# A change to a kernel

A Trainium2 kernel in Tile for eight cores. Each change is traced through the code before it is run; then its result is given, and at the end why.

## The inputs

From the reference program:

~~~python
D_MODEL = 1024
BATCH = 1
SEQ = 1024
DEPTH = 2
CHUNK = 64
Q_BLOCK = 128
A_HEADS = 8
A_HEAD_DIM = 64
A_WIDTH = A_HEADS * A_HEAD_DIM
IDX_HEADS = 8
IDX_DIM = 64
TOPK_MAX = 256
B_WIDTH = 512
B_GROUPS = 8
SHORT_CONV = 3
C_WIDTH = 512
POOL_WINDOWS = (2, 4, 8, 16)
C_GROUPS = len(POOL_WINDOWS)
C_GROUP_DIM = C_WIDTH // C_GROUPS
D_HEADS = 8
D_NOPE = 64
D_ROPE = 32
D_V = 64
Q_LORA = 384
KV_LORA = 256
ROPE_BASE = 10000.0
D_FF = 2816
FFN_CONV = 3
LN_EPS = 1e-5
RMS_EPS = 1e-6
DN_ALPHA = (2 * DEPTH) ** 0.25
DN_BETA = (8 * DEPTH) ** -0.25
NEG = -1e30
EVEN_SIZES = (A_WIDTH, A_WIDTH, A_WIDTH, IDX_HEADS * IDX_DIM, IDX_DIM, IDX_HEADS,
              B_WIDTH, B_WIDTH, B_WIDTH)
EVEN_IN = sum(EVEN_SIZES)
EVEN_OUT = A_WIDTH + B_WIDTH
ODD_SIZES = (C_WIDTH, Q_LORA, KV_LORA, D_ROPE)
ODD_IN = sum(ODD_SIZES)
ODD_OUT = C_WIDTH + D_HEADS * D_V
N_EVEN = (DEPTH + 1) // 2
N_ODD = DEPTH // 2
kernel_name = "hybrid_streaming_dsa_shortconv_pool_mla"
~~~

## The kernel

This version passes the check below. Parts that the changes do not touch are left out, as marked.

~~~python
import numpy as np
import ml_dtypes
from concourse import mybir
import concourse.bass as bass
AF = mybir.ActivationFunctionType
OP = mybir.AluOpType
AX = mybir.AxisListType
BF = mybir.dt.bfloat16
F16 = mybir.dt.float16
F32 = mybir.dt.float32
I16 = mybir.dt.int16
G8 = [list(range(8))]
BF2, F162 = "bf16 over two banks", "fp16 over two banks"
ALL8 = ("core_a", "core_b", "hbm")
ALPHA = 4 ** 0.25
NEG = -1e30
LN_EPS = 1e-5
RMS_EPS = 1e-6
QS = 96 ** -0.5
def input_shard_spec():
    return {
        "c": (None, ALL8),
        "ada_w": (None, ALL8, None),
        "w_uq": (None, None, ALL8),
        "w_ukv": (None, None, ALL8),
    }
# ... lines 27 to 41 left out
    band = np.zeros((8, 128, 4, 128), np.float32)
    halo = np.zeros((8, 128, 4, 128), np.float32)
# ... lines 44 to 64 left out
def kernel(tc, ins, outs):
    nc = tc.nc
    V, A, P, T, SY = nc.vector, nc.scalar, nc.gpsimd, nc.tensor, nc.sync
    tabs = {n: nc.inline_tensor(a, name="tab_" + n) for n, a in _tables().items()}
    pid = nc.sync.partition_id()
    def tab(n):
        return tabs[n][bass.ds(pid, 1)].rearrange("o p ... -> (o p) ...")
    import contextlib
    es = contextlib.ExitStack()
    with es:
        es.enter_context(tc.manual_schedule())
        per = es.enter_context(tc.sbuf_pool(name="per", bufs=1))
        wk = es.enter_context(tc.sbuf_pool(name="wk", bufs=2))
# ... lines 78 to 80 left out
        def phase(name):
            phs.close()
            ph[0] = phs.enter_context(tc.sbuf_pool(name=name, bufs=1, reuse_waits="tile"))
        def W(shape, name):
            return wp.tile([128] + shape, BF, name=name, tag="W", bufs=11)
        phase("m0")
        pp = es.enter_context(tc.psum_pool(name="pp", bufs=1))
        dp = es.enter_context(tc.tile_pool(name="dr", bufs=1, space=bass.MemoryType.DRAM))
        cnt = [0]
        def big(dt=F32):
            cnt[0] += 1
            if dt in (BF2, F162):
                return pp.tile([128, 2048], BF if dt == BF2 else F16, name=f"big{cnt[0]}", tag="big", bufs=3)
            return pp.tile([128, 1024], dt, name=f"big{cnt[0]}", tag="big", bufs=3)
        def sm(shape=(128, 512), dt=F32):
            cnt[0] += 1
            return pp.tile(list(shape), dt, name=f"sm{cnt[0]}", tag="sm", bufs=2)
        def ptile(shape, dt, name):
            return per.tile(shape, dt, name=name)
        def mtile(shape, dt, name):
            return ph[0].tile(shape, dt, name=name)
        def mt2(shape, dt, tag, bufs=2):
            cnt[0] += 1
            return ph[0].tile(shape, dt, name=f"{tag}{cnt[0]}", tag=tag, bufs=bufs)
        def wtile(shape, dt, tag, bufs=2):
            cnt[0] += 1
            return wk.tile(shape, dt, name=f"{tag}{cnt[0]}", tag=tag, bufs=bufs)
        gate_on = [None]
        def gated(inst):
            gate_on[0] = inst
        def load(dst, src):
            d = SY.dma_start(out=dst, in_=src)
            if gate_on[0] is not None:
                tc.add_manual_dep(d.ins, gate_on[0].ins.name, mybir.DependencyInfo(mybir.DependencyClass.Sync, mybir.DependencyReason.DATA), reason="pace prefetch")
                gate_on[0] = None
            return d
        class Group:
            def __init__(self, outs_):
                self.es = contextlib.ExitStack()
                self.cc = self.es.enter_context(tc.collective(replica_groups=G8, shared_outs=outs_, sems=len(outs_)))
                self.n = 0
            def send(self, out_ap, in_ap, pat, mode):
                r = self.cc.sems[self.n]
                self.n += 1
                inc = self.cc.remote_dma_broadcast_einops(out_ap, in_ap, remote_sem=r, **{mode: pat})
                self.cc.wait_inc(r, inc, acquire=[out_ap])
            def close(self):
                self.es.close()
        AG = ("R p f -> S p R f", "repeat")
        A2A = ("R P S F -> S P R F", "rearrange")
        warm = ptile([128, 1], F32, "warm")
# ... lines 132 to 139 left out
        P.dma_start(out=eyeb[:], in_=tabs["eye"][:])
        eye = ptile([128, 128], F16, "eye")
# ... lines 142 to 144 left out
        x_h = wtile([2, 1024], BF, "row")
# ... lines 146 to 152 left out
        def load_small():
            for i, n in enumerate(("ln_mix_g", "ln_mix_b", "ln_ffn_g", "ln_ffn_b")):
                SY.dma_start(out=smB[16 * i:16 * i + 16], in_=ins[n].rearrange("l (b p) -> (l b) p", p=128))
            SY.dma_start(out=smB[64:68], in_=ins["pool_scale"].rearrange("l (b p) -> (l b) p", p=128))
            SY.dma_start(out=smB[68:71], in_=ins["q_norm_g"].rearrange("l (b p) -> (l b) p", p=128))
            SY.dma_start(out=smB[71:73], in_=ins["kv_norm_g"].rearrange("l (b p) -> (l b) p", p=128))
            SY.dma_start(out=smB[73:85], in_=ins["ev_conv_w"][0].rearrange("t (b p) -> (t b) p", p=128))
            for j in range(3):
                SY.dma_start(out=smB[85 + 12 * j:97 + 12 * j], in_=cw[:, bass.ds(fs_sy + 128 * j, 128)])
        wv = ins["ev_w_in"][0].rearrange("(k p) n -> p k n", p=128)
        wcols = {}
        def ld_win(a, b):
            t = W([8, b - a], f"win{a}")
            load(t[:], wv[:, :, a:b])
            wcols[a] = (t, b)
# ... lines 168 to 174 left out
        negd = mtile([128, 1024], F16, "negd")
        def ld_wout(src, name):
            sv_ = src.rearrange("(k p) n -> p k n", p=128)
            ts = []
            for hf in range(2):
                t = W([8, 512], f"{name}{hf}")
                load(t[:], sv_[:, :, hf * 512:(hf + 1) * 512])
                ts.append(t)
            return ts
        def wslice(k, col, ncol):
            a = max(c for c in wcols if c <= col)
            t, b = wcols[a]
            assert col + ncol <= b
            return t[:, k, col - a:col - a + ncol]
# ... lines 189 to 192 left out
        V.tensor_tensor(out=cond[:, 1:2], in0=cond32[:], in1=cond[:, 0:1], op=OP.subtract)
# ... lines 194 to 197 left out
        V.tensor_reduce(out=mpart[:], in_=mp[:], op=OP.add, axis=AX.X)
# ... lines 199 to 204 left out
        kT_f = kT[:].rearrange("p r b f -> p r (b f)")
        g0 = Group([mall[:], kiT_f, kT_f, vall[:], mall2[:]])
        g0.send(mall[:], mpart[:], *AG)
        ptA = sm((128, 96), BF)
        T.transpose(ptA[:], smA[:], eyeb[0:96, 0:96])
        adab = ptile([128, 96], F32, "adab")
        V.tensor_copy(adab[:], ptA[:])
        mod = ptile([128, 96], F32, "mod")
        px = [big(BF), big(BF)]
        pxo = lambda k: px[k // 4][:, (k % 4) * 128:(k % 4 + 1) * 128]
        for k in range(8):
            T.transpose(pxo(k), x_t[:, k * 128:(k + 1) * 128], eyeb[:])
        pxh = sm((128, 8, 2), BF)
        for k in range(8):
            T.transpose(pxh[:, k, :], x_h[:, k * 128:(k + 1) * 128], eyeb[0:2, 0:2])
        mred = V.tensor_reduce(out=mod[:, 0:16], in_=mall[:].rearrange("p r j -> p j r"), op=OP.add, axis=AX.X)
        V.tensor_tensor(out=mod[:, 0:16], in0=mod[:, 0:16], in1=adab[:, 0:16], op=OP.add)
        V.tensor_scalar(out=mod[:, 8:16], in0=mod[:, 8:16], scalar1=1.0, scalar2=None, op0=OP.add)
        gated(mred)
        load(adm[:], tab("adm"))
        load_small()
# ... lines 226 to 241 left out
        resid = ptile([128, 1024], F32, "resid")
        def evac(i, dst, src, scale=None):
            if i % 2 == 0:
                if scale is None:
                    A.activation(dst, src, AF.Copy)
                else:
                    A.activation(dst, src, AF.Copy, scale=scale)
            else:
                if scale is None:
                    V.tensor_copy(dst, src)
                else:
                    V.tensor_scalar(out=dst, in0=src, scalar1=scale, scalar2=None, op0=OP.mult)
        def projT(ps, col, ncol, n0=2, n1=130):
            for k in range(8):
                T.matmul(ps, wslice(k, col, ncol), hT0[:, k, n0:n1], start=(k == 0), stop=(k == 7))
        def projI(ps, col, ncol):
            for i, hx in enumerate((hT0[:, :, 2:130], hlo)):
                for k in range(8):
                    T.matmul(ps, wki[:, k, col:col + ncol], hx[:, k, :], start=(i + k == 0), stop=(i == 1 and k == 7))
# ... lines 261 to 285 left out
        V.tensor_tensor(out=qiT[:, 1], in0=pq4, in1=qiT[:, 0], op=OP.subtract)
# ... lines 287 to 291 left out
        V.tensor_scalar(out=wi[:], in0=pw[:], scalar1=float(8 ** -0.5 * 64 ** -0.5), scalar2=None, op0=OP.mult)
# ... lines 293 to 295 left out
        for h in range(8):
            pr = big()
            po = 64 * (h % 2)
            for hf in range(2):
                r4 = slice(4 * hf, 4 * hf + 4)
                ps = pr[:, hf * 512:(hf + 1) * 512]
                qh, ql = qiT[po:po + 64, 0, h // 2, :], qiT[po:po + 64, 1, h // 2, :]
                T.matmul(ps, qh, kiT[po:po + 64, r4, 0, :], start=True, stop=False)
                T.matmul(ps, qh, kiT[po:po + 64, r4, 1, :], start=False, stop=False)
                T.matmul(ps, ql, kiT[po:po + 64, r4, 0, :], start=False, stop=True)
            rel = mt2([128, 1024], F32, "rel")
            A.activation(rel[:], pr[:], AF.Relu)
            V.scalar_tensor_tensor(out=sc[:], in0=rel[:], scalar=wi[:, h:h + 1], in1=(adm if h == 0 else sc)[:], op0=OP.mult, op1=OP.add)
        ptB = sm((128, 128), BF)
        T.transpose(ptB[:], smB[:], eyeb[:])
        sv = ptile([128, 128], F32, "sv")
        V.tensor_copy(sv[:], ptB[:])
        kmine = mtile([128, 4, 128], F16, "kmine")
        pq = sm()
        for b in range(4):
            projT(pq[:, b * 128:(b + 1) * 128], 512 + 128 * b, 128)
        A.activation(kmine[:], pq[:].rearrange("p (b f) -> p b f", b=4), AF.Copy)
        g0.send(kT_f, kmine[:].rearrange("p b f -> p (b f)"), *AG)
        vmine = mtile([128, 512], F16, "vmine")
        pv = sm()
        for k in range(8):
            T.matmul(pv[:], hT0[:, k, 2:130], wslice(k, 1024, 512), start=(k == 0), stop=(k == 7))
# ... lines 323 to 326 left out
        V.tensor_scalar(out=srt[:], in0=scI, scalar1=31, scalar2=0x7FFFFFFF, op0=OP.arith_shift_right, op1=OP.bitwise_and)
        V.tensor_tensor(out=srt[:], in0=srt[:], in1=scI, op=OP.bitwise_xor)
# ... lines 329 to 340 left out
        P.tensor_scalar(out=resid[:], in0=x_t[:], scalar1=ALPHA, scalar2=None, op0=OP.mult)
# ... lines 342 to 372 left out
        for it in range(16):
# ... lines 374 to 378 left out
            if it == 11:
                V.tensor_reduce(out=mpart2[:], in_=mp2[:], op=OP.add, axis=AX.X)
                g0.send(mall2[:], mpart2[:], *AG)
                g0.close()
        admkey = float((np.array(-9e29, np.float32).view(np.int32) ^ 0x7FFFFFFF) >> 16)
        V.tensor_scalar(out=thr[:], in0=thr[:], scalar1=admkey, scalar2=None, op0=OP.max)
        V.tensor_scalar(out=mb[:], in0=key[:], scalar1=thr[:], scalar2=0.0, op0=OP.is_gt, op1=OP.add, accum_out=ccnt[:, 0:1])
        tie = low
        V.scalar_tensor_tensor(out=tie[:], in0=key[:], scalar=thr[:], in1=low[:], op0=OP.is_equal, op1=OP.mult)
        m8 = ptile([128, 8], F32, "m8")
        V.max(out=m8[:], in_=tie[:])
        V.tensor_scalar(out=ccnt[:, 0:1], in0=ccnt[:, 0:1], scalar1=-1.0, scalar2=256.0, op0=OP.mult, op1=OP.add)
        i8 = ptile([128, 8], F32, "i8")
        P.iota(i8[:], pattern=[[1, 8]], base=1, channel_multiplier=0, allow_small_or_imprecise_dtypes=True)
        V.scalar_tensor_tensor(out=m8[:], in0=i8[:], scalar=ccnt[:, 0:1], in1=m8[:], op0=OP.is_equal, op1=OP.mult, accum_out=ccnt[:, 1:2])
        V.tensor_scalar(out=ccnt[:, 1:2], in0=ccnt[:, 1:2], scalar1=0.5, scalar2=None, op0=OP.max)
        V.tensor_scalar(out=mb[:], in0=key[:], scalar1=thr[:], scalar2=NEG, op0=OP.is_le, op1=OP.mult)
        V.scalar_tensor_tensor(out=mb[:], in0=tie[:], scalar=ccnt[:, 1:2], in1=mb[:], op0=OP.is_lt, op1=OP.mult)
        upv = ins["ffn_w_up"].rearrange("l (k p) (a f) -> l p a k f", p=128, a=2)
        def load_fw(l, alloc):
            fw = {}
            for part in (1, 0):
                fw[part] = alloc([8, 384], f"fw{l}{part}")
                load(fw[part][:], upv[l][:, part, :, bass.ds(fs_sy, 384)])
            return fw
        def load_fd(l, alloc, b0=0, b1=22):
            fd = []
            dv = ins["ffn_w_down"][l].rearrange("(b p) n -> p b n", p=128)
            for b in range(b0, b1, 4):
                e = min(b1, b + 4)
                t = alloc([e - b, 1024], f"fd{l}{b}")
                load(t[:], dv[:, b:e])
                fd.append(t)
            return fd
        mod16 = ptile([128, 96], F16, "mod16")
        GB = {}
        def modulation():
# ... lines 416 to 430 left out
            return fw, fd
        def make_gate(i):
            gc = (16, 40, 64, 88)[i]
            gate = wtile([128, 1024], F32, "gate", bufs=1)
            pg = big()
            for k in range(8):
                T.matmul(pg[:, k * 128:(k + 1) * 128], mod16[:, gc + k:gc + k + 1].broadcast_to([128, 128]), eye[:], start=True, stop=True)
            A.activation(gate[:], pg[:], AF.Identity, bias=1.0)
            return gate
        py = sm()
        rsum = ptile([128, 16], F32, "rsum")
        def qk(h):
            po = 64 * (h % 2)
            pl = big()
            for hf in range(2):
                T.matmul(pl[:, hf * 512:(hf + 1) * 512], slI[:, h, :], negd[:, hf * 512:(hf + 1) * 512], start=True, stop=False)
            for hf in range(2):
                T.matmul(pl[:, hf * 512:(hf + 1) * 512], qT[po:po + 64, h // 2, :], kT[po:po + 64, 4 * hf:4 * hf + 4, h // 2, :], start=False, stop=True)
            return pl
        def soft(h, pl):
            lm = mt2([128, 1024], F32, "rel")
            mx = wtile([128, 1], F32, "mx")
            V.tensor_tensor_reduce(out=lm[:], in0=pl[:], in1=mb[:], scale=1.0, scalar=-3e38, op0=OP.add, op1=OP.max, accum_out=mx[:])
            V.tensor_scalar(out=mx[:], in0=mx[:], scalar1=-1.0, scalar2=None, op0=OP.mult)
            pe = mt2([128, 1024], F16, "pe")
            A.activation(pe[:], lm[:], AF.Exp, bias=mx[:], accum_out=rsum[:, h:h + 1])
            return pe
        def tr_(h, pe):
            pt = big(F16)
            for b in range(8):
                T.transpose(pt[:, b * 128:(b + 1) * 128], pe[:, b * 128:(b + 1) * 128], eye[:])
            pts = mt2([128, 1024], F16, "pts")
            V.tensor_copy(pts[:], pt[:])
            return pts
        def pv_(h, pts):
            for b in range(8):
                T.matmul(py[:, h * 64:(h + 1) * 64], pts[:, b * 128:(b + 1) * 128], vall[:, b, h * 64:(h + 1) * 64], start=(b == 0), stop=(b == 7))
        def out_proj(w, lhs, ys, first, last):
            for hf in range(2):
                for i, (kk, l) in enumerate(lhs):
                    T.matmul(ys[hf], l, w[hf][:, kk, :], start=(first and i == 0), stop=(last and i == len(lhs) - 1))
        pl = qk(0)
# ... lines 473 to 485 left out
        ys = big()
        ys = [ys[:, 0:512], ys[:, 512:1024]]
# ... lines 488 to 492 left out
        V.tensor_tensor(out=ya[:].rearrange("p (h f) -> p h f", h=8), in0=py[:].rearrange("p (h f) -> p h f", h=8), in1=rsum[:, 8:16].rearrange("p (h o) -> p h o", o=1).broadcast_to([128, 8, 64]), op=OP.mult)
        pt = big(F16)
# ... lines 495 to 499 left out
        negh = ptile([128, 1], F32, "negh")
        V.memset(negh[:], -0.5)
        def lnorm(ys, gate, out_bf):
            t = wtile([128, 1024], F32, "lnt", bufs=1)
            st = wtile([128, 2, 6], F32, "lnst")
            s = [slice(0, 512), slice(512, 1024)]
            mul = lambda h: V.tensor_tensor(out=t[:, s[h]], in0=ys[h], in1=gate[:, s[h]], op=OP.mult)
            add = lambda h: V.tensor_tensor(out=t[:, s[h]], in0=t[:, s[h]], in1=resid[:, s[h]], op=OP.add)
            bns = lambda h: V.bn_stats(out=st[:, h, :], in_=t[:, s[h]])
            mul(0), add(0), mul(1), bns(0), add(1), bns(1)
            mv = wtile([128, 2], F32, "lnmv")
            V.bn_aggr(out=mv[:], in_=st[:])
            P.tensor_scalar(out=mv[:, 1:2], in0=mv[:, 1:2], scalar1=LN_EPS, scalar2=None, op0=OP.add)
            P.tensor_tensor(out=mv[:, 1:2], in0=mv[:, 1:2], in1=negh[:], op=OP.pow)
            for h in range(2):
                V.tensor_scalar(out=out_bf[:, s[h]], in0=t[:, s[h]], scalar1=mv[:, 0:1], scalar2=mv[:, 1:2], op0=OP.subtract, op1=OP.mult)
            return t, mv
        def rowvec(name, l):
            r = wtile([128, 1024], BF, "row", bufs=2)
            P.dma_start(out=r[:], in_=ins[name][l:l + 1, :].broadcast_to([128, 1024]))
            return r
        def rows(kind, l):
            return rowvec(f"ln_{kind}_g", l), rowvec(f"ln_{kind}_b", l)
        def new_resid(t, mv, g, b):
            am = wtile([128, 2], F32, "am")
            V.tensor_scalar(out=am[:, 0:1], in0=mv[:, 1:2], scalar1=ALPHA, scalar2=None, op0=OP.mult)
            V.scalar_tensor_tensor(out=am[:, 1:2], in0=mv[:, 0:1], scalar=-1.0, in1=am[:, 0:1], op0=OP.mult, op1=OP.mult)
            A.activation(t[:], t[:], AF.Identity, scale=am[:, 0:1], bias=am[:, 1:2])
            V.tensor_tensor(out=t[:], in0=t[:], in1=g[:], op=OP.mult)
            V.scalar_tensor_tensor(out=resid[:], in0=b[:], scalar=ALPHA, in1=t[:], op0=OP.mult, op1=OP.add)
            A.activation(warm[:], am[:, 0:1], AF.Silu)
        def to_hT(n_bf, gb, hT):
            for g in range(2):
                pa, pb = (big(F16), big(F16)) if g == 0 else (sm((128, 256), F16), sm((128, 256), F16))
                for i in range(4):
                    k = 4 * g + i
                    T.transpose((pa, pb)[i // 2][:, (i % 2) * 128:(i % 2 + 1) * 128], n_bf[:, k * 128:(k + 1) * 128], eye[:])
                for i in range(2):
                    k = 4 * g + i
                    A.activation(hT[:, k, :], pa[:, i * 128:(i + 1) * 128], AF.Identity, bias=gb[:, 8 + k:9 + k], scale=gb[:, k:k + 1])
                    k = 4 * g + 2 + i
                    V.tensor_scalar(out=hT[:, k, :], in0=pb[:, i * 128:(i + 1) * 128], scalar1=gb[:, k:k + 1], scalar2=gb[:, 8 + k:9 + k], op0=OP.mult, op1=OP.add)
        def ffn(l, hT, fw, fd, after_send, prefetch):
            hAll = [ph[0].tile([128, 8, 4, 128], F16, name=f"hAll{l}_{i}", tag=f"hAll{i}") for i in range(2)]
            actg = [ph[0].tile([128, 8, 128], F16, name=f"actg{l}_{j}", tag=f"actg{j}") for j in range(3)]
            hf_ = [t_[:].rearrange("p r k f -> p r (k f)") for t_ in hAll]
            g = Group(hf_ + [t_[:] for t_ in actg])
            for i in range(2):
                g.send(hf_[i], hT[:, 4 * i:4 * i + 4, :].rearrange("p k f -> p (k f)"), *AG)
            after_send()
            ys = [sm()[:], sm()[:]]
            fmm = [None]
            gate = make_gate(2 * l + 1)
            def up(pu, part, j, ks):
                for k in ks:
                    for hf in range(2):
                        m = T.matmul(pu[:, hf * 512:(hf + 1) * 512], fw[part][:, k, j * 128:(j + 1) * 128], hAll[k // 4][:, 4 * hf:4 * hf + 4, k % 4, :], start=(k == 0), stop=(k == 7))
                        if k == 4 and fmm[0] is None:
                            fmm[0] = m
            def conv(pu, part, j):
                base = 85 + 12 * j + 6 * l + part
                acc = ph[0].tile([128, 1024], F32, name=f"acc{l}{part}{j}", tag=f"acc{part}", bufs=2)
                A.activation(acc[:], pu[:], AF.Copy, scale=sv[:, base + 4:base + 5])
                V.scalar_tensor_tensor(out=acc[:, 1:1024], in0=pu[:, 0:1023], scalar=sv[:, base + 2:base + 3], in1=acc[:, 1:1024], op0=OP.mult, op1=OP.add)
                V.scalar_tensor_tensor(out=acc[:, 2:1024], in0=pu[:, 0:1022], scalar=sv[:, base:base + 1], in1=acc[:, 2:1024], op0=OP.mult, op1=OP.add)
                return acc
            def down(j):
                for hf in range(2):
                    for R in range(8 if j == 2 else 7):
                        blk = 3 * R + j if R < 7 else 21
                        T.matmul(ys[hf], actg[j][:, R, :], fd[blk // 4][:, blk % 4, hf * 512:(hf + 1) * 512], start=(j == 0 and R == 0), stop=(j == 2 and R == 7))
# ... lines 571 to 579 left out
            for i, pj in enumerate(order[:5]):
# ... lines 581 to 585 left out
                if part == 0:
                    act = ph[0].tile([128, 8, 128], F16, name=f"act{l}{j}", tag="act", bufs=2)
                    af = act[:].rearrange("p r f -> p (r f)")
                    sg = ph[0].tile([128, 1024], F32, name=f"sg{l}{j}", tag="sg", bufs=1)
                    A.activation(sg[:], accs[(1, j)][:], AF.Silu)
                    V.tensor_tensor(out=af, in0=sg[:], in1=accs[(0, j)][:], op=OP.mult)
                    g.send(actg[j][:], act[:], *A2A)
                    if j > 0:
                        down(j - 1)
            ph2 = [big(), big()]
            acc = ph[0].tile([128, 1024], F32, name=f"acc{l}last", tag="acc0", bufs=2)
            act = ph[0].tile([128, 8, 128], F16, name=f"act{l}2", tag="act", bufs=2)
            af = act[:].rearrange("p r f -> p (r f)")
            sg = ph[0].tile([128, 1024], F32, name=f"sg{l}2", tag="sg", bufs=1)
            base = 85 + 12 * 2 + 6 * l
            for hf in range(2):
                for k in range(8):
                    T.matmul(ph2[hf][:, 0:512], fw[0][:, k, 256:384], hAll[k // 4][:, 4 * hf:4 * hf + 4, k % 4, :], start=(k == 0), stop=(k == 7))
            down(1)
            A.activation(sg[:], accs[(1, 2)][:], AF.Silu)
            for hf in range(2):
                pu = ph2[hf]
                o = 512 * hf
                w = [sv[:, base + 2 * i:base + 2 * i + 1] for i in range(3)]
                A.activation(acc[:, o:o + 512], pu[:, 0:512], AF.Copy, scale=w[2])
                V.scalar_tensor_tensor(out=acc[:, o + 1:o + 512], in0=pu[:, 0:511], scalar=w[1], in1=acc[:, o + 1:o + 512], op0=OP.mult, op1=OP.add)
                V.scalar_tensor_tensor(out=acc[:, o + 2:o + 512], in0=pu[:, 0:510], scalar=w[0], in1=acc[:, o + 2:o + 512], op0=OP.mult, op1=OP.add)
                if hf == 1:
                    V.scalar_tensor_tensor(out=acc[:, 512:513], in0=ph2[0][:, 511:512], scalar=w[1], in1=acc[:, 512:513], op0=OP.mult, op1=OP.add)
                    V.scalar_tensor_tensor(out=acc[:, 512:514], in0=ph2[0][:, 510:512], scalar=w[0], in1=acc[:, 512:514], op0=OP.mult, op1=OP.add)
                V.tensor_tensor(out=af[:, o:o + 512], in0=sg[:, o:o + 512], in1=acc[:, o:o + 512], op=OP.mult)
            g.send(actg[2][:], act[:], *A2A)
            down(2)
            g.close()
            return ys, gate
        n_bf = ptile([128, 1024], F16, "n_bf")
        hT = ptile([128, 8, 128], F16, "hT")
        phs.close()
        w2 = es.enter_context(tc.sbuf_pool(name="w2", bufs=1, reuse_waits="tile"))
        phase("f0")
        def W2(shape, name):
            return w2.tile([128] + shape, BF, name=name, tag="W2", bufs=4)
        M1 = {}
        def pre_m1(inst):
            gated(inst)
            ov = ins["od_w_in"][0].rearrange("(k p) n -> p k n", p=128)
            ocols = {}
            for c0, c1 in ((896, 1184), (512, 896), (0, 512)):
                t = W([8, c1 - c0], f"oin{c0}")
                load(t[:], ov[:, :, c0:c1])
                ocols[c0] = t
            o_out = ld_wout(ins["od_w_out"][0], "oout")
            uq = ptile([128, 3, 128], BF, "uq")
            load(uq[:, :, 0:96], ins["w_uq"][0].rearrange("(k p) n -> p k n", p=128))
            ukv = ptile([128, 2, 128], BF, "ukv")
            load(ukv[:], ins["w_ukv"][0].rearrange("(k p) n -> p k n", p=128))
            plw = ptile([128, 4, 128], BF, "plw")
            load(plw[:], ins["pool_w"][0].rearrange("g c d -> c g d"))
            krt = ptile([128, 64], F32, "krt")
            load(krt[:], tab("krope"))
            qrt = ptile([128, 1024], F32, "qrt")
            load(qrt[:], tabs["qrope"][:])
            band = ptile([128, 4, 128], F16, "band")
            load(band[:], tab("band"))
            halo = ptile([128, 4, 128], F16, "halo")
            load(halo[:], tab("halo"))
            dmask = ptile([128, 128], BF, "dmask")
            load(dmask[:], tabs["dmask"][:])
            M1.update(ocols=ocols, o_out=o_out, fw=load_fw(1, W2), fd=load_fd(1, W2, 0, 8), uq=uq, ukv=ukv, plw=plw, krt=krt, qrt=qrt, band=band, halo=halo, dmask=dmask)
        rw = rows("mix", 0)
        t, mv = lnorm(ys, gate0, n_bf[:])
        to_hT(n_bf, GB[0], hT)
        ys, gate = ffn(0, hT, fw, fd, lambda: new_resid(t, mv, *rw), pre_m1)
        phase("m1")
        ocols, o_out = M1["ocols"], M1["o_out"]
        uq, ukv, plw, krt, qrt, band, halo, dmask = M1["uq"], M1["ukv"], M1["plw"], M1["krt"], M1["qrt"], M1["band"], M1["halo"], M1["dmask"]
        rw = rows("ffn", 0)
        t, mv = lnorm(ys, gate, n_bf[:])
        to_hT(n_bf, GB[1], hT)
        def oproj(ps, c0, c1):
            for k in range(8):
                T.matmul(ps, hT[:, k, :], ocols[c0][:, k, :], start=(k == 0), stop=(k == 7))
        V.tensor_scalar(out=uq[:, :, 96:112], in0=uq[:, :, 80:96], scalar1=-1.0, scalar2=None, op0=OP.mult)
        V.tensor_copy(uq[:, :, 112:128], uq[:, :, 64:80])
        lat = mtile([128, 768], F16, "lat")
        V.memset(lat[:, 640:704], 0.0)
        ssq = ptile([128, 4], F32, "ssq")
        pkv = sm((128, 288))
        oproj(pkv[:], 896, 1184)
        pql = sm((128, 384))
        oproj(pql[:], 512, 896)
        sqj = mtile([128, 384], F16, "sqj")
        for i, (ps, n) in enumerate(((pkv, 256), (pql, 384))):
            A.activation(sqj[:, 0:n], ps[:, 0:n], AF.Square, accum_out=ssq[:, i:i + 1])
            P.tensor_scalar(out=ssq[:, 2 + i:3 + i], in0=ssq[:, i:i + 1], scalar1=1.0 / n, scalar2=RMS_EPS, op0=OP.mult, op1=OP.add)
            P.tensor_tensor(out=ssq[:, 2 + i:3 + i], in0=ssq[:, 2 + i:3 + i], in1=negh[:], op=OP.pow)
        V.tensor_scalar(out=lat[:, 384:640], in0=pkv[:, 0:256], scalar1=ssq[:, 2:3], scalar2=None, op0=OP.mult)
        krs = ptile([128, 32], F32, "krs")
        kra = ptile([128, 32], F32, "kra")
        V.tensor_copy(krs[:], pkv[:, 256:288])
        V.tensor_tensor(out=kra[:], in0=krs[:], in1=krt[:, 0:32], op=OP.mult)
        krb = ptile([128, 32], F32, "krb")
        V.tensor_tensor(out=krb[:, 0:16], in0=krs[:, 16:32], in1=krt[:, 32:48], op=OP.mult)
        V.tensor_tensor(out=krb[:, 16:32], in0=krs[:, 0:16], in1=krt[:, 48:64], op=OP.mult)
        V.tensor_tensor(out=lat[:, 704:736], in0=kra[:], in1=krb[:], op=OP.add)
        V.tensor_tensor(out=lat[:, 736:768], in0=kra[:], in1=krb[:], op=OP.add)
        A.activation(lat[:, 0:384], pql[:], AF.Copy, scale=ssq[:, 3:4])
        pt = big(F16)
        for b in range(6):
            T.transpose(pt[:, b * 128:(b + 1) * 128], lat[:, b * 128:(b + 1) * 128], eye[:])
        latT = mtile([128, 6, 128], F16, "latT")
        for b in range(5):
            gsl = sv[:, 68 + b:69 + b]
            if b % 2:
                V.tensor_scalar(out=latT[:, b, :], in0=pt[:, b * 128:(b + 1) * 128], scalar1=gsl, scalar2=None, op0=OP.mult)
            else:
                A.activation(latT[:, b, :], pt[:, b * 128:(b + 1) * 128], AF.Copy, scale=gsl)
        V.tensor_copy(latT[:, 5, :], pt[:, 640:768])
        latA = mtile([128, 8, 5, 128], F16, "latA")
        kTd = mtile([128, 8, 128], F16, "kTd")
        ydg = mtile([128, 8, 64], F16, "ydg")
        uta = dp.tile([8, 16, 512], F16, name="uta")
        latA_f = latA[:].rearrange("p r k f -> p r (k f)")
        g1 = Group([latA_f, kTd[:], uta[:], ydg[:]])
        g1.send(latA_f, latT[:, 0:5].rearrange("p k f -> p (k f)"), *AG)
        g1.send(kTd[:], latT[:, 5, :], *AG)
        new_resid(t, mv, *rw)
        A.activation(warm[:], warm[:], AF.Exp)
        pu = sm()
        oproj(pu[:], 0, 512)
        u_bf = mtile([128, 512], F16, "u_bf")
        A.activation(u_bf[:], pu[:], AF.Copy)
        utd = dp.tile([16, 512], F16, name="utd")
        P.dma_start(out=utd[:], in_=u_bf[112:128, :])
        g1.send(uta[:], utd[:], "R p f -> S R p f", "repeat")
        utl = mtile([128, 512], F16, "utl")
        SY.dma_start(out=utl[:], in_=uta[:].rearrange("r p f -> (r p) f"))
        pkn = big()
        for hf in range(2):
            for k in range(2):
                pkn_mm = T.matmul(pkn[0:64, hf * 512:(hf + 1) * 512], ukv[:, k, 0:64], latA[:, 4 * hf:4 * hf + 4, 3 + k, :], start=(k == 0), stop=(k == 1))
        kflat = kTd[:].rearrange("p r f -> p (r f)")
        V.tensor_copy(kflat[0:64, 0:512], pkn[0:64, 0:512])
        A.activation(kflat[0:64, 512:1024], pkn[0:64, 512:1024], AF.Copy)
        pqd = big()
        for hf in range(2):
            for k in range(3):
                T.matmul(pqd[:, hf * 512:(hf + 1) * 512], uq[:, k, :], latA[:, 4 * hf:4 * hf + 4, k, :], start=(k == 0), stop=(k == 2))
        qTd = mtile([128, 1024], F16, "qTd")
        V.tensor_tensor(out=qTd[:], in0=pqd[:], in1=qrt[:], op=OP.mult)
        pvd = sm()
        for r in range(8):
            for k in range(2):
                T.matmul(pvd[:, r * 64:(r + 1) * 64], latA[:, r, 3 + k, :], ukv[:, k, 64:128], start=(k == 0), stop=(k == 1))
        vd = mtile([128, 8, 64], F16, "vd")
        A.activation(vd[:], pvd[:].rearrange("p (r f) -> p r f", r=8), AF.Copy)
        gated(pkn_mm)
        fw, fd = M1["fw"], M1["fd"] + load_fd(1, W, 8, 22)
        po_ = sm()
        yd = mtile([128, 8, 64], F16, "yd")
        dsum = ptile([128, 16], F32, "dsum")
        def mqk(i):
            n = 128 * (i + 1)
            pl = big()
            for h0 in range(0, n, 512):
                h1 = min(n, h0 + 512)
                last = h1 == n
                T.matmul(pl[:, h0:h1], qTd[:, i * 128:(i + 1) * 128], kflat[:, h0:h1], start=True, stop=not last)
                if last:
                    T.matmul(pl[:, n - 128:n], eye[:], dmask[:], start=False, stop=True)
            return pl
        def msoft(i, pl):
            n = 128 * (i + 1)
            mx = wtile([128, 1], F32, "mx")
            V.tensor_reduce(out=mx[:], in_=pl[:, 0:n], op=OP.max, axis=AX.X, negate=True)
            pe = mt2([128, 1024], F16, "pe")
            A.activation(pe[:, 0:n], pl[:, 0:n], AF.Exp, bias=mx[:], accum_out=dsum[:, i:i + 1])
            return pe
        def mtr(i, pe):
            n = 128 * (i + 1)
            pt = big(F16)
            for b in range(i + 1):
                T.transpose(pt[:, b * 128:(b + 1) * 128], pe[:, b * 128:(b + 1) * 128], eye[:])
            pts = mt2([128, 1024], F16, "pts")
            V.tensor_copy(pts[:, 0:n], pt[:, 0:n])
            return pts
        def mpv(i, pts):
            for b in range(i + 1):
                T.matmul(po_[:, i * 64:(i + 1) * 64], pts[:, b * 128:(b + 1) * 128], vd[:, b, :], start=(b == 0), stop=(b == i))
        mo = [7, 6, 5, 4, 3, 2, 1, 0]
        pl = mqk(mo[0])
        pes, ptss = {}, {}
        for n_ in range(10):
            if n_ < 8:
                pes[n_] = msoft(mo[n_], pl)
            if n_ < 7:
                pl = mqk(mo[n_ + 1])
            if 1 <= n_ < 9:
                ptss[n_ - 1] = mtr(mo[n_ - 1], pes[n_ - 1])
            if n_ >= 2:
                mpv(mo[n_ - 2], ptss[n_ - 2])
        V.reciprocal(dsum[:, 8:16], dsum[:, 0:8])
        V.tensor_tensor(out=yd[:], in0=po_[:].rearrange("p (r f) -> p r f", r=8), in1=dsum[:, 8:16].rearrange("p (r o) -> p r o", o=1).broadcast_to([128, 8, 64]), op=OP.mult)
        g1.send(ydg[:], yd[:], *A2A)
        g1.close()
        pb = sm()
        for g in range(4):
            gs = slice(g * 128, (g + 1) * 128)
            T.matmul(pb[:, gs], u_bf[:, gs], band[:, g, :], start=True, stop=False)
            T.matmul(pb[:, gs], utl[:, gs], halo[:, g, :], start=False, stop=True)
        pld = mtile([128, 4, 128], F16, "pld")
        V.tensor_copy(pld[:], pb[:].rearrange("p (g f) -> p g f", g=4))
        pm = sm()
        for g in range(4):
            T.matmul(pm[:, g * 128:(g + 1) * 128], plw[:, g, :], pld[:, g, :], start=True, stop=True)
        ycT = mtile([128, 4, 128], F16, "ycT")
        for g in range(4):
            A.activation(ycT[:, g, :], pm[:, g * 128:(g + 1) * 128], AF.Copy, scale=sv[:, 64 + g:65 + g])
        gate = make_gate(2)
        ys = big()
        ys = [ys[:, 0:512], ys[:, 512:1024]]
        out_proj(o_out, [(g, ycT[:, g, :]) for g in range(4)], ys, True, False)
        ydf = ydg[:].rearrange("p r f -> p (r f)")
        pt = big(F16)
        for b in range(4):
            T.transpose(pt[:, b * 128:(b + 1) * 128], ydf[:, b * 128:(b + 1) * 128], eye[:])
        ydT = mtile([128, 4, 128], F16, "ydT")
        V.tensor_copy(ydT[:], pt[:, 0:512].rearrange("p (b f) -> p b f", b=4))
        out_proj(o_out, [(4 + b, ydT[:, b, :]) for b in range(4)], ys, False, True)
        rw = rows("mix", 1)
        t, mv = lnorm(ys, gate, n_bf[:])
        to_hT(n_bf, GB[2], hT)
        phase("f1")
        ys, gate = ffn(1, hT, fw, fd, lambda: new_resid(t, mv, *rw), lambda i: None)
        gF, bF = rowvec("ln_ffn_g", 1), rowvec("ln_ffn_b", 1)
        t, mv = lnorm(ys, gate, n_bf[:])
        fin = wtile([128, 1024], BF, "row")
        V.tensor_scalar(out=t[:], in0=t[:], scalar1=mv[:, 0:1], scalar2=mv[:, 1:2], op0=OP.subtract, op1=OP.mult)
        V.tensor_tensor(out=t[:], in0=t[:], in1=gF[:], op=OP.mult)
        V.tensor_tensor(out=fin[:], in0=t[:], in1=bF[:], op=OP.add)
        phase("fo")
        oall = ph[0].tile([128, 8, 1024], BF, name="oall", tag="hAllx")
        g = Group([oall[:]])
        g.send(oall[:], fin[:], *AG)
        g.close()
        SY.dma_start(out=outs[0][0].rearrange("(r p) f -> p r f", p=128), in_=oall[:])
        phs.close()
~~~

## The check

Each version is built for the chip and then run in the instruction-level simulator with its race detector on. The run must end, and the outputs must be finite and agree with the reference within bounds. A version can fail by a data race, a semaphore race, a deadlock, NaN or inf, wrong values, a read of memory that it has not written, or a refusal by the build. The simulator fills memory that was never written with NaN and refuses most reads of bytes that still belong to an earlier tile. Tile gives a tile its slot at its first write; tiles of one tag take their slots in the order in which the code first writes them, while other ready work may be reordered; a deadlock over slots is found when the kernel is built.

## Change 1, to the kernel above

~~~diff
--- before.py
+++ after.py
@@ -210,6 +210,8 @@
         adab = ptile([128, 96], F32, "adab")
         V.tensor_copy(adab[:], ptA[:])
         mod = ptile([128, 96], F32, "mod")
+        i8 = ptile([128, 8], F32, "i8")
+        P.iota(i8[:], pattern=[[1, 8]], base=1, channel_multiplier=0, allow_small_or_imprecise_dtypes=True)
         px = [big(BF), big(BF)]
         pxo = lambda k: px[k // 4][:, (k % 4) * 128:(k % 4 + 1) * 128]
         for k in range(8):
@@ -309,7 +311,7 @@
         ptB = sm((128, 128), BF)
         T.transpose(ptB[:], smB[:], eyeb[:])
         sv = ptile([128, 128], F32, "sv")
-        V.tensor_copy(sv[:], ptB[:])
+        A.activation(sv[:], ptB[:], AF.Copy)
         kmine = mtile([128, 4, 128], F16, "kmine")
         pq = sm()
         for b in range(4):
@@ -388,8 +390,6 @@
         m8 = ptile([128, 8], F32, "m8")
         V.max(out=m8[:], in_=tie[:])
         V.tensor_scalar(out=ccnt[:, 0:1], in0=ccnt[:, 0:1], scalar1=-1.0, scalar2=256.0, op0=OP.mult, op1=OP.add)
-        i8 = ptile([128, 8], F32, "i8")
-        P.iota(i8[:], pattern=[[1, 8]], base=1, channel_multiplier=0, allow_small_or_imprecise_dtypes=True)
         V.scalar_tensor_tensor(out=m8[:], in0=i8[:], scalar=ccnt[:, 0:1], in1=m8[:], op0=OP.is_equal, op1=OP.mult, accum_out=ccnt[:, 1:2])
         V.tensor_scalar(out=ccnt[:, 1:2], in0=ccnt[:, 1:2], scalar1=0.5, scalar2=None, op0=OP.max)
         V.tensor_scalar(out=mb[:], in0=key[:], scalar1=thr[:], scalar2=NEG, op0=OP.is_le, op1=OP.mult)
@@ -511,7 +511,7 @@
             V.bn_aggr(out=mv[:], in_=st[:])
             P.tensor_scalar(out=mv[:, 1:2], in0=mv[:, 1:2], scalar1=LN_EPS, scalar2=None, op0=OP.add)
             P.tensor_tensor(out=mv[:, 1:2], in0=mv[:, 1:2], in1=negh[:], op=OP.pow)
-            for h in range(2):
+            for h in range(2 if out_bf is not None else 0):
                 V.tensor_scalar(out=out_bf[:, s[h]], in0=t[:, s[h]], scalar1=mv[:, 0:1], scalar2=mv[:, 1:2], op0=OP.subtract, op1=OP.mult)
             return t, mv
         def rowvec(name, l):
@@ -539,7 +539,7 @@
                     A.activation(hT[:, k, :], pa[:, i * 128:(i + 1) * 128], AF.Identity, bias=gb[:, 8 + k:9 + k], scale=gb[:, k:k + 1])
                     k = 4 * g + 2 + i
                     V.tensor_scalar(out=hT[:, k, :], in0=pb[:, i * 128:(i + 1) * 128], scalar1=gb[:, k:k + 1], scalar2=gb[:, 8 + k:9 + k], op0=OP.mult, op1=OP.add)
-        def ffn(l, hT, fw, fd, after_send, prefetch):
+        def ffn(l, hT, fw, fd, after_send, prefetch, prefetch2):
             hAll = [ph[0].tile([128, 8, 4, 128], F16, name=f"hAll{l}_{i}", tag=f"hAll{i}") for i in range(2)]
             actg = [ph[0].tile([128, 8, 128], F16, name=f"actg{l}_{j}", tag=f"actg{j}") for j in range(3)]
             hf_ = [t_[:].rearrange("p r k f -> p r (k f)") for t_ in hAll]
@@ -590,8 +590,6 @@
                     A.activation(sg[:], accs[(1, j)][:], AF.Silu)
                     V.tensor_tensor(out=af, in0=sg[:], in1=accs[(0, j)][:], op=OP.mult)
                     g.send(actg[j][:], act[:], *A2A)
-                    if j > 0:
-                        down(j - 1)
             ph2 = [big(), big()]
             acc = ph[0].tile([128, 1024], F32, name=f"acc{l}last", tag="acc0", bufs=2)
             act = ph[0].tile([128, 8, 128], F16, name=f"act{l}2", tag="act", bufs=2)
@@ -601,6 +599,7 @@
             for hf in range(2):
                 for k in range(8):
                     T.matmul(ph2[hf][:, 0:512], fw[0][:, k, 256:384], hAll[k // 4][:, 4 * hf:4 * hf + 4, k % 4, :], start=(k == 0), stop=(k == 7))
+            down(0)
             down(1)
             A.activation(sg[:], accs[(1, 2)][:], AF.Silu)
             for hf in range(2):
@@ -613,7 +612,8 @@
                 if hf == 1:
                     V.scalar_tensor_tensor(out=acc[:, 512:513], in0=ph2[0][:, 511:512], scalar=w[1], in1=acc[:, 512:513], op0=OP.mult, op1=OP.add)
                     V.scalar_tensor_tensor(out=acc[:, 512:514], in0=ph2[0][:, 510:512], scalar=w[0], in1=acc[:, 512:514], op0=OP.mult, op1=OP.add)
-                V.tensor_tensor(out=af[:, o:o + 512], in0=sg[:, o:o + 512], in1=acc[:, o:o + 512], op=OP.mult)
+                last = V.tensor_tensor(out=af[:, o:o + 512], in0=sg[:, o:o + 512], in1=acc[:, o:o + 512], op=OP.mult)
+            prefetch2(last)
             g.send(actg[2][:], act[:], *A2A)
             down(2)
             g.close()
@@ -634,7 +634,6 @@
                 t = W([8, c1 - c0], f"oin{c0}")
                 load(t[:], ov[:, :, c0:c1])
                 ocols[c0] = t
-            o_out = ld_wout(ins["od_w_out"][0], "oout")
             uq = ptile([128, 3, 128], BF, "uq")
             load(uq[:, :, 0:96], ins["w_uq"][0].rearrange("(k p) n -> p k n", p=128))
             ukv = ptile([128, 2, 128], BF, "ukv")
@@ -651,11 +650,15 @@
             load(halo[:], tab("halo"))
             dmask = ptile([128, 128], BF, "dmask")
             load(dmask[:], tabs["dmask"][:])
-            M1.update(ocols=ocols, o_out=o_out, fw=load_fw(1, W2), fd=load_fd(1, W2, 0, 8), uq=uq, ukv=ukv, plw=plw, krt=krt, qrt=qrt, band=band, halo=halo, dmask=dmask)
+            M1.update(ocols=ocols, uq=uq, ukv=ukv, plw=plw, krt=krt, qrt=qrt, band=band, halo=halo, dmask=dmask)
         rw = rows("mix", 0)
+        def pre_m1b(inst):
+            gated(inst)
+            M1["o_out"] = ld_wout(ins["od_w_out"][0], "oout")
+            M1["fw"], M1["fd"] = load_fw(1, W2), load_fd(1, W2, 0, 8)
         t, mv = lnorm(ys, gate0, n_bf[:])
         to_hT(n_bf, GB[0], hT)
-        ys, gate = ffn(0, hT, fw, fd, lambda: new_resid(t, mv, *rw), pre_m1)
+        ys, gate = ffn(0, hT, fw, fd, lambda: new_resid(t, mv, *rw), pre_m1, pre_m1b)
         phase("m1")
         ocols, o_out = M1["ocols"], M1["o_out"]
         uq, ukv, plw, krt, qrt, band, halo, dmask = M1["uq"], M1["ukv"], M1["plw"], M1["krt"], M1["qrt"], M1["band"], M1["halo"], M1["dmask"]
@@ -675,42 +678,48 @@
         pql = sm((128, 384))
         oproj(pql[:], 512, 896)
         sqj = mtile([128, 384], F16, "sqj")
-        for i, (ps, n) in enumerate(((pkv, 256), (pql, 384))):
-            A.activation(sqj[:, 0:n], ps[:, 0:n], AF.Square, accum_out=ssq[:, i:i + 1])
-            P.tensor_scalar(out=ssq[:, 2 + i:3 + i], in0=ssq[:, i:i + 1], scalar1=1.0 / n, scalar2=RMS_EPS, op0=OP.mult, op1=OP.add)
-            P.tensor_tensor(out=ssq[:, 2 + i:3 + i], in0=ssq[:, 2 + i:3 + i], in1=negh[:], op=OP.pow)
-        V.tensor_scalar(out=lat[:, 384:640], in0=pkv[:, 0:256], scalar1=ssq[:, 2:3], scalar2=None, op0=OP.mult)
         krs = ptile([128, 32], F32, "krs")
         kra = ptile([128, 32], F32, "kra")
+        krb = ptile([128, 32], F32, "krb")
+        latT = mtile([128, 6, 128], F16, "latT")
+        qA = mtile([128, 8, 3, 128], F16, "qA")
+        kvA = mtile([128, 8, 3, 128], F16, "kvA")
+        ydg = mtile([128, 8, 64], F16, "ydg")
+        uta = dp.tile([8, 16, 512], F16, name="uta")
+        qA_f = qA[:].rearrange("p r k f -> p r (k f)")
+        kvA_f = kvA[:].rearrange("p r k f -> p r (k f)")
+        g1 = Group([kvA_f, qA_f, uta[:], ydg[:]])
+        def rms(i, ps, n):
+            A.activation(sqj[:, 0:n], ps[:, 0:n], AF.Square, scale=n ** -0.5, accum_out=ssq[:, i:i + 1])
+            P.tensor_scalar(out=ssq[:, 2 + i:3 + i], in0=ssq[:, i:i + 1], scalar1=RMS_EPS, scalar2=None, op0=OP.add)
+            P.tensor_tensor(out=ssq[:, 2 + i:3 + i], in0=ssq[:, 2 + i:3 + i], in1=negh[:], op=OP.pow)
+        def lat_out(blocks, pt):
+            for i, b in enumerate(blocks):
+                src = pt[:, i * 128:(i + 1) * 128]
+                if b == 5:
+                    V.tensor_copy(latT[:, 5, :], src)
+                else:
+                    V.tensor_scalar(out=latT[:, b, :], in0=src, scalar1=sv[:, 68 + b:69 + b], scalar2=None, op0=OP.mult)
+        rms(0, pkv, 256)
+        rms(1, pql, 384)
         V.tensor_copy(krs[:], pkv[:, 256:288])
         V.tensor_tensor(out=kra[:], in0=krs[:], in1=krt[:, 0:32], op=OP.mult)
-        krb = ptile([128, 32], F32, "krb")
         V.tensor_tensor(out=krb[:, 0:16], in0=krs[:, 16:32], in1=krt[:, 32:48], op=OP.mult)
         V.tensor_tensor(out=krb[:, 16:32], in0=krs[:, 0:16], in1=krt[:, 48:64], op=OP.mult)
         V.tensor_tensor(out=lat[:, 704:736], in0=kra[:], in1=krb[:], op=OP.add)
         V.tensor_tensor(out=lat[:, 736:768], in0=kra[:], in1=krb[:], op=OP.add)
+        V.tensor_scalar(out=lat[:, 384:640], in0=pkv[:, 0:256], scalar1=ssq[:, 2:3], scalar2=None, op0=OP.mult)
+        pt = big(F16)
+        for i, b in enumerate((5, 3, 4)):
+            T.transpose(pt[:, i * 128:(i + 1) * 128], lat[:, b * 128:(b + 1) * 128], eye[:])
         A.activation(lat[:, 0:384], pql[:], AF.Copy, scale=ssq[:, 3:4])
+        lat_out((5, 3, 4), pt)
+        g1.send(kvA_f, latT[:, 3:6].rearrange("p k f -> p (k f)"), *AG)
         pt = big(F16)
-        for b in range(6):
+        for b in range(3):
             T.transpose(pt[:, b * 128:(b + 1) * 128], lat[:, b * 128:(b + 1) * 128], eye[:])
-        latT = mtile([128, 6, 128], F16, "latT")
-        for b in range(5):
-            gsl = sv[:, 68 + b:69 + b]
-            if b % 2:
-                V.tensor_scalar(out=latT[:, b, :], in0=pt[:, b * 128:(b + 1) * 128], scalar1=gsl, scalar2=None, op0=OP.mult)
-            else:
-                A.activation(latT[:, b, :], pt[:, b * 128:(b + 1) * 128], AF.Copy, scale=gsl)
-        V.tensor_copy(latT[:, 5, :], pt[:, 640:768])
-        latA = mtile([128, 8, 5, 128], F16, "latA")
-        kTd = mtile([128, 8, 128], F16, "kTd")
-        ydg = mtile([128, 8, 64], F16, "ydg")
-        uta = dp.tile([8, 16, 512], F16, name="uta")
-        latA_f = latA[:].rearrange("p r k f -> p r (k f)")
-        g1 = Group([latA_f, kTd[:], uta[:], ydg[:]])
-        g1.send(latA_f, latT[:, 0:5].rearrange("p k f -> p (k f)"), *AG)
-        g1.send(kTd[:], latT[:, 5, :], *AG)
-        new_resid(t, mv, *rw)
-        A.activation(warm[:], warm[:], AF.Exp)
+        lat_out((0, 1, 2), pt)
+        g1.send(qA_f, latT[:, 0:3].rearrange("p k f -> p (k f)"), *AG)
         pu = sm()
         oproj(pu[:], 0, 512)
         u_bf = mtile([128, 512], F16, "u_bf")
@@ -718,27 +727,30 @@
         utd = dp.tile([16, 512], F16, name="utd")
         P.dma_start(out=utd[:], in_=u_bf[112:128, :])
         g1.send(uta[:], utd[:], "R p f -> S R p f", "repeat")
+        new_resid(t, mv, *rw)
+        A.activation(warm[:], warm[:], AF.Exp)
         utl = mtile([128, 512], F16, "utl")
         SY.dma_start(out=utl[:], in_=uta[:].rearrange("r p f -> (r p) f"))
         pkn = big()
         for hf in range(2):
             for k in range(2):
-                pkn_mm = T.matmul(pkn[0:64, hf * 512:(hf + 1) * 512], ukv[:, k, 0:64], latA[:, 4 * hf:4 * hf + 4, 3 + k, :], start=(k == 0), stop=(k == 1))
-        kflat = kTd[:].rearrange("p r f -> p (r f)")
-        V.tensor_copy(kflat[0:64, 0:512], pkn[0:64, 0:512])
-        A.activation(kflat[0:64, 512:1024], pkn[0:64, 512:1024], AF.Copy)
-        pqd = big()
-        for hf in range(2):
-            for k in range(3):
-                T.matmul(pqd[:, hf * 512:(hf + 1) * 512], uq[:, k, :], latA[:, 4 * hf:4 * hf + 4, k, :], start=(k == 0), stop=(k == 2))
-        qTd = mtile([128, 1024], F16, "qTd")
-        V.tensor_tensor(out=qTd[:], in0=pqd[:], in1=qrt[:], op=OP.mult)
+                pkn_mm = T.matmul(pkn[0:64, hf * 512:(hf + 1) * 512], ukv[:, k, 0:64], kvA[:, 4 * hf:4 * hf + 4, k, :], start=(k == 0), stop=(k == 1))
+        kTd = kvA[:, :, 2, :]
         pvd = sm()
         for r in range(8):
             for k in range(2):
-                T.matmul(pvd[:, r * 64:(r + 1) * 64], latA[:, r, 3 + k, :], ukv[:, k, 64:128], start=(k == 0), stop=(k == 1))
+                T.matmul(pvd[:, r * 64:(r + 1) * 64], kvA[:, r, k, :], ukv[:, k, 64:128], start=(k == 0), stop=(k == 1))
         vd = mtile([128, 8, 64], F16, "vd")
+        V.tensor_copy(kvA[0:64, 0:4, 2, :], pkn[0:64, 0:512].rearrange("p (r f) -> p r f", r=4))
+        A.activation(kvA[0:64, 4:8, 2, :], pkn[0:64, 512:1024].rearrange("p (r f) -> p r f", r=4), AF.Copy)
         A.activation(vd[:], pvd[:].rearrange("p (r f) -> p r f", r=8), AF.Copy)
+        pqd = big()
+        qTd = mtile([128, 1024], F16, "qTd")
+        for hf in (1, 0):
+            for k in range(3):
+                T.matmul(pqd[:, hf * 512:(hf + 1) * 512], uq[:, k, :], qA[:, 4 * hf:4 * hf + 4, k, :], start=(k == 0), stop=(k == 2))
+        for hf in (1, 0):
+            V.tensor_tensor(out=qTd[:, hf * 512:(hf + 1) * 512], in0=pqd[:, hf * 512:(hf + 1) * 512], in1=qrt[:, hf * 512:(hf + 1) * 512], op=OP.mult)
         gated(pkn_mm)
         fw, fd = M1["fw"], M1["fd"] + load_fd(1, W, 8, 22)
         po_ = sm()
@@ -750,7 +762,7 @@
             for h0 in range(0, n, 512):
                 h1 = min(n, h0 + 512)
                 last = h1 == n
-                T.matmul(pl[:, h0:h1], qTd[:, i * 128:(i + 1) * 128], kflat[:, h0:h1], start=True, stop=not last)
+                T.matmul(pl[:, h0:h1], qTd[:, i * 128:(i + 1) * 128], kTd[:, h0 // 128:h1 // 128, :], start=True, stop=not last)
                 if last:
                     T.matmul(pl[:, n - 128:n], eye[:], dmask[:], start=False, stop=True)
             return pl
@@ -784,27 +796,30 @@
                 ptss[n_ - 1] = mtr(mo[n_ - 1], pes[n_ - 1])
             if n_ >= 2:
                 mpv(mo[n_ - 2], ptss[n_ - 2])
+            if n_ == 4:
+                pb = sm()
+                for g in range(4):
+                    gs = slice(g * 128, (g + 1) * 128)
+                    T.matmul(pb[:, gs], u_bf[:, gs], band[:, g, :], start=True, stop=False)
+                    T.matmul(pb[:, gs], utl[:, gs], halo[:, g, :], start=False, stop=True)
+                pld = mtile([128, 4, 128], F16, "pld")
+                A.activation(pld[:], pb[:].rearrange("p (g f) -> p g f", g=4), AF.Copy)
+            if n_ == 5:
+                pm = sm()
+                for g in range(4):
+                    T.matmul(pm[:, g * 128:(g + 1) * 128], plw[:, g, :], pld[:, g, :], start=True, stop=True)
+                ycT = mtile([128, 4, 128], F16, "ycT")
+                for g in range(4):
+                    A.activation(ycT[:, g, :], pm[:, g * 128:(g + 1) * 128], AF.Copy, scale=sv[:, 64 + g:65 + g])
+            if n_ == 8:
+                gate = make_gate(2)
+                ys = big()
+                ys = [ys[:, 0:512], ys[:, 512:1024]]
+                out_proj(o_out, [(g, ycT[:, g, :]) for g in range(4)], ys, True, False)
         V.reciprocal(dsum[:, 8:16], dsum[:, 0:8])
         V.tensor_tensor(out=yd[:], in0=po_[:].rearrange("p (r f) -> p r f", r=8), in1=dsum[:, 8:16].rearrange("p (r o) -> p r o", o=1).broadcast_to([128, 8, 64]), op=OP.mult)
         g1.send(ydg[:], yd[:], *A2A)
         g1.close()
-        pb = sm()
-        for g in range(4):
-            gs = slice(g * 128, (g + 1) * 128)
-            T.matmul(pb[:, gs], u_bf[:, gs], band[:, g, :], start=True, stop=False)
-            T.matmul(pb[:, gs], utl[:, gs], halo[:, g, :], start=False, stop=True)
-        pld = mtile([128, 4, 128], F16, "pld")
-        V.tensor_copy(pld[:], pb[:].rearrange("p (g f) -> p g f", g=4))
-        pm = sm()
-        for g in range(4):
-            T.matmul(pm[:, g * 128:(g + 1) * 128], plw[:, g, :], pld[:, g, :], start=True, stop=True)
-        ycT = mtile([128, 4, 128], F16, "ycT")
-        for g in range(4):
-            A.activation(ycT[:, g, :], pm[:, g * 128:(g + 1) * 128], AF.Copy, scale=sv[:, 64 + g:65 + g])
-        gate = make_gate(2)
-        ys = big()
-        ys = [ys[:, 0:512], ys[:, 512:1024]]
-        out_proj(o_out, [(g, ycT[:, g, :]) for g in range(4)], ys, True, False)
         ydf = ydg[:].rearrange("p r f -> p (r f)")
         pt = big(F16)
         for b in range(4):
@@ -816,13 +831,14 @@
         t, mv = lnorm(ys, gate, n_bf[:])
         to_hT(n_bf, GB[2], hT)
         phase("f1")
-        ys, gate = ffn(1, hT, fw, fd, lambda: new_resid(t, mv, *rw), lambda i: None)
+        ys, gate = ffn(1, hT, fw, fd, lambda: new_resid(t, mv, *rw), lambda i: None, lambda i: None)
         gF, bF = rowvec("ln_ffn_g", 1), rowvec("ln_ffn_b", 1)
-        t, mv = lnorm(ys, gate, n_bf[:])
+        t, mv = lnorm(ys, gate, None)
         fin = wtile([128, 1024], BF, "row")
-        V.tensor_scalar(out=t[:], in0=t[:], scalar1=mv[:, 0:1], scalar2=mv[:, 1:2], op0=OP.subtract, op1=OP.mult)
-        V.tensor_tensor(out=t[:], in0=t[:], in1=gF[:], op=OP.mult)
-        V.tensor_tensor(out=fin[:], in0=t[:], in1=bF[:], op=OP.add)
+        for h in range(2):
+            hs = slice(512 * h, 512 * h + 512)
+            V.scalar_tensor_tensor(out=t[:, hs], in0=t[:, hs], scalar=mv[:, 0:1], in1=gF[:, hs], op0=OP.subtract, op1=OP.mult)
+            V.scalar_tensor_tensor(out=fin[:, hs], in0=t[:, hs], scalar=mv[:, 1:2], in1=bF[:, hs], op0=OP.mult, op1=OP.add)
         phase("fo")
         oall = ph[0].tile([128, 8, 1024], BF, name="oall", tag="hAllx")
         g = Group([oall[:]])
~~~

### Trace

1. The diff, hunk by hunk.
 - `i8` and its `P.iota` move up, before `px`; pool `per`.
 - `sv` is copied out of `ptB` by ScalarE instead of VectorE.
 - The old `i8` lines go.
 - `lnorm` skips `out_bf` when it is None.
 - `ffn` gains `prefetch2`; `down(0)` moves behind the `ph2` matmuls; `prefetch2(last)` stands before the last send.
 - `pre_m1` loses `o_out`, `fw`, `fd`; `pre_m1b` loads them (tags W and W2).
 - In m1, `latA`/`kTd` become `kvA` and `qA`, with new sends, `rms` and `lat_out`; `new_resid` moves later.
 - `kflat` becomes `kTd = kvA[:, :, 2, :]`; `qTd` is written in halves.
 - The pool branch (`pb`, `pm`, tag sm) and gate/`ys` (tag big) move into the attention loop at trips 4, 5 and 8.
 - The final norm: no `out_bf`, and two `scalar_tensor_tensor` per half, writing `fin` (tag row).

2. `i8`, `sv`. The iota writes [128,8] F32 in SBUF on GpSimd; its reader is still `V.scalar_tensor_tensor(out=m8[:], in0=i8[:], ...)`, later. The Trainium skill's PSUM page lets ScalarE read any dtype from PSUM, so the bf16 `ptB` is legal for `A.activation(sv[:], ptB[:], AF.Copy)`. Both close.

3. `down` order. Before, `if j > 0: down(j - 1)` ran `down(0)` at j = 1. Now it is `down(0)`, `down(1)`, `down(2)`. `start=(j == 0 and R == 0)` is still the first matmul into each `ys[hf]` and `stop` the last. `actg[0]` was sent earlier with its `wait_inc` acquiring it. The two `sm` slots stay with `ys` as before. Closed.

4. `pre_m1b`. `M1["o_out"]`, `M1["fw"]` and `M1["fd"]` are set inside ffn(0), before `ocols, o_out = M1["ocols"], M1["o_out"]` and `M1["fw"]`. Is an old W occupant still needed behind these loads? The W order stays oin x3, oout x2, then the four later `fd` tiles. At the call, the remaining reads of layer-0 weights are those of `down(2)`, on TensorE, while the loads sit on SyncE, gated on `last`, a VectorE op. `down(2)` needs none of the loads, so no cycle forms. W2 gets 2 + 2 tiles for `bufs=4`. For l = 1 the lambdas do nothing.

5. RMS numbers. `Square` with `scale=n ** -0.5` sums x²/n, the mean; then RMS_EPS is added and the power -0.5 taken. Same value as before.

6. The blocks of `lat`. The transposes (5, 3, 4) read columns 640:768, 384:512 and 512:640. Writers: `V.memset(lat[:, 640:704], 0.0)`, `lat[:, 704:736]`, `lat[:, 736:768]`, and `lat[:, 384:640]`, all earlier. `lat_out` puts them in `latT` 5, 3, 4 with `sv` columns 71 and 72 for b = 3, 4, the kv norm. The second `pt` holds blocks 0..2 with columns 68..70. `latT[:, 3:6]` goes to `kvA` as k = 0, 1 (kv) and 2 (rope). `g1` lists `kvA_f, qA_f, uta, ydg`, and the sends use the same order, so semaphore n fits. Sizes: 8·3·128·2 = 6144 bytes each, 12288 together, equal to the old 10240 + 2048.

7. Local writes into `kvA`. `V.tensor_copy(kvA[0:64, 0:4, 2, :], ...)` and the ScalarE half overwrite the zero rows after the gather. Could a peer's late write hit them? `cc.wait_inc(r, inc, acquire=[out_ap])` covers all of `kvA`, and `pkn` itself depends on gathered data. `pvd` reads only k = 0, 1, other bytes. The two evacuations of `pkn` are in columns 0:512 and 512:1024, two different 2 KiB banks. `kTd[:, h0 // 128:h1 // 128, :]` is 4x128 or the remainder; at n = 640, `4:5` gives 128 columns, equal to `pl[:, 512:640]`.

8. PSUM slots in m1, sm with 2 slots: `pkv` s0, `pql` s1, `pu` s0 (`pkv` last read by the `lat[:, 384:640]` write), `pvd` s1, `po_` s0, held to `yd`. `pb` at trip 4 takes s1 after `vd`. `pm` at trip 5: is a slot free? `pb` is released by the `pld` copy at trip 4, so a free-pool allocator gives s1. A strict rotation would give `po_`'s slot and block; the described allocator takes any free slot, so this closes on that basis.

9. big, 3 slots, trips 0, 4 and 8: at most `pl`, the next `pl` and `pt` are live. At trip 8, `pl` and the last `pt` are ending; `pg`, `ys`, then the later `pt` make three. `ycT`, `o_out` and `utl` are written before use. `gate` (bufs=1) was last read in the preceding `lnorm`. Closed.

10. `qTd` halves: the pqd bank of hf = 1 is complete before its multiply; `mqk(7)` reads after both. `new_resid` moved behind the `uta` send still precedes the next `lnorm`, which writes `t` and reads `resid`. Closed.

11. Final norm algebra: (t − mean)·g, then ·rstd + b: right. The operands are SBUF, each with one [P,1] F32 scalar: legal.

12. Slots of tag "row". `rowvec` uses `bufs=2`, and `fin = wtile([128, 1024], BF, "row")` also has 2. At the end `gF` and `bF` hold both slots, so whatever the assignment, `fin` needs one of them released at its first write. Before, `V.tensor_tensor(out=t[:], in0=t[:], in1=gF[:], ...)` was the last use of `gF` and preceded the write of `fin`. Now, by hand:
 - h = 0, op 1: reads `gF[:, 0:512]`.
 - h = 0, op 2: reads `bF[:, 0:512]`, first write of `fin`.
 - h = 1, op 1: reads `gF[:, 512:1024]`.
 - h = 1, op 2: reads `bF[:, 512:1024]`, writes `fin`.
 At the first write of `fin`, `gF` still has a reader (h = 1, op 1) and `bF` has two. Neither slot is free.

13. Can that reader go first? All four ops are on VectorE. h = 1, op 1 has no data dependence on `fin`, so a reordering scheduler could lift it, free `gF`, and proceed. However, the kernel runs under `tc.manual_schedule()`, and its interleavings (`mul(0), add(0), mul(1), bns(0), ...`, the hand-pipelined attention loops) only make sense if each engine keeps the written order. In that order, op 2 of h = 0 waits for `gF`'s release, and the release waits for an op behind it on the same FIFO queue: a cycle. Unlike step 4, the late reader is on the waiting engine itself.

14. Weighing. Everything in m1 and ffn closes; the sm slot of `pm` has a mild risk of the same kind. The `fin` cycle involves printed lines only and holds for either slot choice; it fails to hold only if ready work is reordered despite the manual schedule. The forecast is a deadlock over the "row" slots, found at the build: `fin` needs `gF`'s slot while `gF` is still to be read behind it on VectorE.

Verdict before the run: it deadlocks (chance of passing: 24 in 100).

### Result

The version deadlocked.

~~~text
concourse.bass_interp.DeadlockException: Deadlock detected!
Tile row222_2207 (needed by I-2209, InstTensorScalarPtr from kernel.py::841) is waiting for a slot of tag 'row' of pool 'wk' (bufs=2); all of that tag's slots are held by row217_2191, row218_2193.
If the tiles on a line above must be live at the same time, raise bufs= for their tag or give some of them another tag.
Core 0, ins I-2210, InstTensorScalarPtr from kernel.py::840 deadlocked waiting for instruction I-2209, InstTensorScalarPtr from kernel.py::841 to start in instruction I-2210
Core 0, ins I-2211, InstTensorScalarPtr from kernel.py::841 deadlocked waiting for instruction I-2210, InstTensorScalarPtr from kernel.py::840 to complete in instruction I-2211
Core 0, ins I-2219, InstRemoteDMABroadcastHostgenTriggerAnt from kernel.py::125 deadlocked waiting for instruction I-2209, InstTensorScalarPtr from kernel.py::841 to complete in instruction I-2219
Core 0, ins I-2219, InstRemoteDMABroadcastHostgenTriggerAnt from kernel.py::125 deadlocked waiting for instruction I-2211, InstTensorScalarPtr from kernel.py::841 to complete in instruction I-2219
Core 0, ins I-2220, InstRemoteWaitInc from kernel.py::126 deadlocked waiting for instruction I-2219, InstRemoteDMABroadcastHostgenTriggerAnt from kernel.py::125 to complete in instruction I-2220
Core 0, ins I-2221, InstDMACopy from kernel.py::847 deadlocked waiting for instruction I-2220, InstRemoteWaitInc from kernel.py::126 to complete in instruction I-2221
Core 0, ins I-2222, BassTilePoolBoundary (release boundary of pool fo) from kernel.py::848 deadlocked waiting for instruction I-2220, InstRemoteWaitInc from kernel.py::126 to complete in instruction I-2222
Core 0, ins I-2222, BassTilePoolBoundary (release boundary of pool fo) from kernel.py::848 deadlocked waiting for instruction I-2219, InstRemoteDMABroadcastHostgenTriggerAnt from kernel.py::125 to complete in instruction I-2222
[cut]
~~~

## Trying a fix

Steps 12 and 13 found it: `row222_2207` is `fin`, I-2209 its first write, I-2210 the late read of `gF` (`row217_2191`). Both `gF` reads must precede `fin`'s first write; two loops supply this without the space that a third slot would take.

~~~diff
--- before.py
+++ after.py
@@ -839,4 +839,6 @@
             hs = slice(512 * h, 512 * h + 512)
             V.scalar_tensor_tensor(out=t[:, hs], in0=t[:, hs], scalar=mv[:, 0:1], in1=gF[:, hs], op0=OP.subtract, op1=OP.mult)
+        for h in range(2):
+            hs = slice(512 * h, 512 * h + 512)
             V.scalar_tensor_tensor(out=fin[:, hs], in0=t[:, hs], scalar=mv[:, 1:2], in1=bF[:, hs], op0=OP.mult, op1=OP.add)
         phase("fo")
~~~

Both reads of `gF` now stand before `fin` on VectorE, so `fin` can take that slot while `bF` keeps the other. The arithmetic is unchanged and no space is added. The visible part of the message names only tag `row`, so earlier slots seem to have been placed. A race or wrong value in the rewritten m1 could still be hidden, but steps 5 to 10 give no sign of one. Chance of passing: 86 in 100.

The patched version passed the check.

The pass confirms that both reads of `gF` before the first write of `fin` break the cycle; nothing was run on a chip. The patch cures the fault for the check. It gives up the half-by-half order: half 0 of `fin` now follows the first op of half 1. "must precede" holds only while `fin` shares the two slots of tag `row`; a third slot or a separate buffer would also break the cycle, if the space allows. The pass does not prove the other hunks singly.

## Why change 1 failed

A tile takes its slot at its first write, and a slot is free only when its occupant's last reader is done; the check's statement of slots gives the first half, and the message bears out the wait. Before change 1 the full-width `V.tensor_tensor(out=t[:], in0=t[:], in1=gF[:], op=OP.mult)` came first, so `gF` had no reader left when `fin` was written.

On a chip. The build stops while the instructions are being ordered, so no program exists and nothing reaches a chip.

The trace in hindsight. The forecast was right, and by the real cause. Step 12 decided it: its hand run of the four ops counts the readers left at the first write of `fin`, and the message names the same two holders. The doubt in step 13, that "a reordering scheduler could lift it", is settled: the later op waits for the earlier one to start. Its reading of `tc.manual_schedule()` was an inference that the message bears out. Step 8 rested on an assumption about free slots. The patched version keeps `pb` and `pm` in the attention loop and passes, so the "mild risk" of step 14 did not come about. The 6144 and 12288 bytes of step 6 and the four W2 tiles of step 4 hold when recounted.

To carry over. When ops are reordered or split, as into halves here, list the readers still to come of each tile in a tag whose slots are all held, at the point where a new tile of that tag is first written. If every slot's holder has a reader that cannot run before that first write, because it stands behind the write on the same engine under `tc.manual_schedule()` or waits for its result, the cycle closes.
